# A change to a kernel

A Trainium2 kernel in Tile for eight cores. Each change is traced through the code before it is run; then its result is given, and at the end why.

## The inputs

From the reference program:

~~~python
D_MODEL = 1024
BATCH = 1
SEQ = 512
DEPTH = 1
S5_WIDTH = D_MODEL // 2
S5_GROUP_SIZE = 16
S5_GROUPS = S5_WIDTH // S5_GROUP_SIZE
S5_STATE = 64
S5_DT_MIN = 1e-3
S5_DT_MAX = 1e-1
POOL_WIDTH = D_MODEL // 2
POOL_WINDOWS = (2, 4, 8, 16)
POOL_GROUP_SIZE = POOL_WIDTH // len(POOL_WINDOWS)
ATTN_HEADS = 16
HEAD_DIM = 64
ATTN_WIDTH = ATTN_HEADS * HEAD_DIM
ATTN_PATTERNS = ((128, 1), (512, 4), (2048, 16))
ATTN_BLOCK = 64
N_BRANCHES = 3
IN_WIDTH = S5_WIDTH + POOL_WIDTH + 3 * ATTN_WIDTH + N_BRANCHES * D_MODEL
D_FF = 4 * D_MODEL
NORM_EPS = 1e-6
NEG_INF = -1e30
kernel_name = 'hybrid_s5_pool_dilated_attn_encoder'
_drawn_inputs = setup_float32
def setup_float32(seed: int = 0) -> dict:
    key = jax.random.key(0)
    ks = jax.random.split(key, 24)
    f32 = jnp.float32
    def nrm(k, shape, scale):
        return jax.random.normal(k, shape, f32) * scale
    G, N, P = S5_GROUPS, S5_STATE, S5_GROUP_SIZE
    n_idx = jnp.arange(N, dtype=f32)
    return {
        'x': nrm(ks[0], (BATCH, SEQ, D_MODEL), 1.0),
        'norm_mix': 1.0 + nrm(ks[1], (DEPTH, D_MODEL), 0.02),
        'w_in': nrm(ks[2], (DEPTH, D_MODEL, IN_WIDTH), D_MODEL ** -0.5),
        's5_lam_re': -0.5 + nrm(ks[3], (DEPTH, 2, G, N), 0.01),
        's5_lam_im': math.pi * n_idx + nrm(ks[4], (DEPTH, 2, G, N), 0.01),
        's5_log_dt': jax.random.uniform(ks[5], (DEPTH, 2, G), f32, math.log(S5_DT_MIN), math.log(S5_DT_MAX)),
        's5_b_re': nrm(ks[6], (DEPTH, 2, G, N, P), (2 * P) ** -0.5),
        's5_b_im': nrm(ks[7], (DEPTH, 2, G, N, P), (2 * P) ** -0.5),
        's5_c_re': nrm(ks[8], (DEPTH, 2, G, P, N), N ** -0.5),
        's5_c_im': nrm(ks[9], (DEPTH, 2, G, P, N), N ** -0.5),
        's5_d': nrm(ks[10], (DEPTH, S5_WIDTH), 1.0),
        's5_w_glu': nrm(ks[11], (DEPTH, S5_WIDTH, S5_WIDTH), S5_WIDTH ** -0.5),
        'pool_w': nrm(ks[12], (DEPTH, len(POOL_WINDOWS), POOL_GROUP_SIZE, POOL_GROUP_SIZE), POOL_GROUP_SIZE ** -0.5),
        'pool_scale': 1.0 + nrm(ks[13], (DEPTH, POOL_WIDTH), 0.1),
        'w_branch_s5': nrm(ks[14], (DEPTH, S5_WIDTH, D_MODEL), S5_WIDTH ** -0.5),
        'w_branch_pool': nrm(ks[15], (DEPTH, POOL_WIDTH, D_MODEL), POOL_WIDTH ** -0.5),
        'w_branch_attn': nrm(ks[16], (DEPTH, ATTN_WIDTH, D_MODEL), ATTN_WIDTH ** -0.5),
        'w_out': nrm(ks[17], (DEPTH, D_MODEL, D_MODEL), D_MODEL ** -0.5),
        'norm_mlp': 1.0 + nrm(ks[18], (DEPTH, D_MODEL), 0.02),
        'w_up': nrm(ks[19], (DEPTH, D_MODEL, D_FF), D_MODEL ** -0.5),
        'w_down': nrm(ks[20], (DEPTH, D_FF, D_MODEL), D_FF ** -0.5),
        'norm_final': 1.0 + nrm(ks[21], (D_MODEL,), 0.02),
    }
def setup_float32(seed=0):
    import zlib
    import numpy as np
    out = dict(_drawn_inputs(seed))
    spreads = {}
    factors = {'norm_mix': 4.517,
     's5_lam_re': 8.0,
     's5_b_re': 3.334,
     's5_b_im': 3.39,
     's5_c_re': 3.368,
     's5_c_im': 3.361,
     'norm_mlp': 3.419,
     'norm_final': 2.757}
    for name, (base, spread) in spreads.items():
        noise = np.random.default_rng([zlib.crc32(name.encode()), seed]).standard_normal(out[name].shape)
        drawn = base * np.exp(spread * noise) if base else spread * noise
        out[name] = jnp.asarray(drawn.astype(out[name].dtype))
    for name, factor in factors.items():
        out[name] = (out[name] * factor).astype(out[name].dtype)
    return out
def setup_inputs():
    return {k: jnp.asarray(v).astype(jnp.bfloat16) for k, v in setup_float32(0).items()}
~~~

## The kernel

This version passes the check below. Parts that the changes do not touch are left out, as marked.

~~~python
import math
import ml_dtypes
import numpy as np
import concourse.bass as bass
from concourse import mybir
F32 = mybir.dt.float32
BF = mybir.dt.bfloat16
AF = mybir.ActivationFunctionType
OP = mybir.AluOpType
DBG = False
L = 512
NEG = -1e30
MAGIC = 12582912.0
# ... lines 14 to 36 left out
    mult = (d <= 64) * 1.0 + ((d % 4 == 0) & (d <= 256)) + (d % 16 == 0)
# ... lines 38 to 47 left out
        hi = np.minimum(t + right + 1, L)
        lo = np.maximum(t - left, 0)
# ... lines 50 to 82 left out
def kernel(tc, ins, outs):
    nc = tc.nc
    V, S, G, T, SP = nc.vector, nc.scalar, nc.gpsimd, nc.tensor, nc.sync
    out = outs[0]
    tab_d = nc.inline_tensor(attn_tables(), name="attn_tab")
    pool_d = nc.inline_tensor(np.repeat(pool_tables(), 2, axis=0), name="pool_tab")
    bfc_d = nc.inline_tensor(bf_consts(), name="bf_consts")
    fc_d = nc.inline_tensor(f_consts(), name="f_consts")
    idn_d = nc.inline_tensor(np.eye(128).astype(ml_dtypes.bfloat16), name="idn")
    pid = SP.partition_id()
    pid_v = V.partition_id()
# ... lines 94 to 99 stand in the diff
        def ps(shape, dt=F32):
            return P.tile(shape, dt, tag="ps", name="ps")
        def ps2(shape, dt=F32):
            return P2.tile(shape, dt, tag="pv", name="pv")
        def dump(name, ap):
            if DBG:
                t = nc.dram_tensor("dbg_" + name, list(ap.shape), ap.dtype)
                SP.dma_start(out=t[:], in_=ap)
        def mm(o, l, r, st, sp, **kw):
            T.matmul(o, lhsT=l, rhs=r, start=st, stop=sp, **kw)
        xt = [B.tile([128, 1024], BF, name=f"xt{t}") for t in range(4)]
        idn = B.tile([128, 128], BF, name="idn")
        S.dma_start(out=idn[:], in_=idn_d[:])
# ... lines 113 to 116 left out
        for k, nm in ((0, "s5_lam_re"), (4, "s5_lam_im")):
# ... lines 118 to 125 left out
        G.dma_start(out=pk2[0:8, :], in_=ins["norm_mix"][0].rearrange("(a b) -> a b", b=128))
        fc = B.tile([128, 201], F32, name="fc")
        S.dma_start(out=fc[:], in_=fc_d[:])
# ... lines 129 to 132 left out
        G.dma_start(out=pk2[8:16, :], in_=ins["norm_mlp"][0].rearrange("(a b) -> a b", b=128))
        G.dma_start(
            out=pk2[17:21, :].rearrange("g (t p) -> g t p", p=16),
            in_=ins["s5_d"][0].rearrange("(g p) -> g p", p=16).unsqueeze(1).to_broadcast([4, 8, 16]),
        )
        bsb = B.tile([128, 2, 4, 16], BF, name="bsb")
        cnat = B.tile([64, 2, 128], BF, name="cnat")
        win = ins["w_in"][0].rearrange("(k p) c -> p k c", p=128)
        def load_w(nm, off, n, eng=SP):
            w = B.tile([128, 8, n], BF, name=nm)
# ... lines 143 to 150 stand in the diff
                in_=ins["s5_c_" + nm][0].rearrange("d g p n -> (g p) d n"),
            )
        for i, nm in enumerate(("re", "im")):
            for d in range(2):
                SP.dma_start(
# ... lines 156 to 162 stand in the diff
        cst2 = B.tile([128, 1392], BF, name="cst2")
        SP.dma_start(out=cst2[:], in_=bfc_d[:, 960:2352])
        wv = load_w("wv", pid * 128 + 3072, 128)
        Zc = bfc[:, 0:960].rearrange("p (g c) -> p g c", g=4)
        Yc = cst2[:, 0:896].rearrange("p (t c) -> p t c", t=8)
        Sc = cst2[:, 896:1136]
        mskF = cst2[:, 1136:1264]
        mskB = cst2[:, 1264:1392]
        pgrp = SP.snap(pid >> 1)
        wg = [load_w("wg2", pid * 128 + 6144, 128)]
        wp = load_w("wp", pgrp * 128 + 512, 128)
        ptab = B.tile([128, 4, 144], BF, name="ptab")
        SP.dma_start(out=ptab[:], in_=pool_d[bass.ds(pid, 1)].rearrange("g p j c -> p (g j) c"))
        pw = B.tile([128, 64], BF, name="pw")
        SP.dma_start(out=pw[:], in_=ins["pool_w"][0, 0])
        wg = [load_w(f"wg{b}", pid * 128 + 4096 + 1024 * b, 128) for b in range(2)] + wg
        wglu = B.tile([128, 4, 64], BF, name="wglu")
        SP.dma_start(out=wglu[:], in_=ins["s5_w_glu"][0].rearrange("(q s) c -> q s c", s=4))
        wat = B.tile([128, 8, 128], BF, name="wat")
        SP.dma_start(out=wat[:], in_=ins["w_branch_attn"][0].rearrange("(q s) c -> q s c", s=8))
        wpl = B.tile([128, 4, 128], BF, name="wpl")
        SP.dma_start(out=wpl[:], in_=ins["w_branch_pool"][0].rearrange("(q s) c -> q s c", s=4))
        ws5 = B.tile([128, 4, 128], BF, name="ws5")
        SP.dma_start(out=ws5[:], in_=ins["w_branch_s5"][0].rearrange("(q s) c -> q s c", s=4))
        wo = B.tile([128, 8, 128], BF, name="wo")
        SP.dma_start(out=wo[:], in_=ins["w_out"][0].rearrange("(q s) c -> q s c", s=8))
# ... lines 189 to 194 left out
        SP.dma_start(out=wu[:], in_=ins["w_up"][0].rearrange("(s p) c -> p s c", p=128))
        wd = B.tile([128, 4, 1024], BF, name="wd")
        SP.dma_start(out=wd[:], in_=ins["w_down"][0].rearrange("(s p) c -> p s c", p=128))
        gfin = B.tile([128, 256], BF, name="gfin")
        gf = ins["norm_final"][:].rearrange("(q f) -> q f", f=256)
        for q in range(4):
            SP.dma_start(out=gfin[32 * q : 32 * q + 32, :], in_=gf[q : q + 1, :].to_broadcast([32, 256]))
        yall = B.tile([128, 4, 512], BF, name="yall")
        ygall = B.tile([128, 4, 512], BF, name="ygall")
        plall = B.tile([128, 4, 512], BF, name="plall")
        atall = [B.tile([128, 8, 256], BF, name=f"atall{i}") for i in range(2)]
        mall = [B.tile([128, 8, 256], BF, name=f"mall{i}") for i in range(2)]
        hall = atall
# ... lines 208 to 214 stand in the diff
                if split:
                    n = cc.remote_dma_broadcast_einops(
                        o, i, remote_sem=s_, repeat="R (q s) f -> S (R q) s f", sizes={"s": split}
                    )
# ... lines 219 to 224 stand in the diff
            V.memset(nhalf[:], -0.5)
            ebase = B.tile([128, 4], F32, name="ebase")
# ... lines 227 to 237 stand in the diff
            gmix, gmlp = pf[:, 0:8], pf[:, 8:16]
            pscale = pf[0:64, 16:17]
            dcol = pf[:, 17:21]
            ssq = B.tile([128, 4], F32, name="ssq")
            rstd = B.tile([128, 4], F32, name="rstd")
            xn = [B.tile([128, 8, 256], BF, name=f"xn{i}") for i in range(2)]
            dgs = {}
            def x_stats(t, use_act):
                c = slice(t, t + 1)
                junk = W.tile([128, 1024], BF, name="junk")
                if use_act:
                    S.activation(junk[:], xt[t][:], AF.Square, accum_out=ssq[:, c])
                else:
                    V.tensor_tensor_reduce(
                        out=junk[:], in0=xt[t][:], in1=xt[t][:], scale=1.0, scalar=0.0,
                        op0=OP.mult, op1=OP.add, accum_out=ssq[:, c],
                    )
            def x_rstd(hh):
                c = slice(2 * hh, 2 * hh + 2)
                ms = W.tile([128, 2], F32, name="ms")
                V.tensor_scalar(ms[:], ssq[:, c], 1.0 / 1024, 1e-6, OP.mult, OP.add)
# ... lines 259 to 269 stand in the diff
                    t = 2 * hh + ti
                    hi, lo = dgs[t]
                    for k in range(8):
                        o = px[k // 2][:, k % 2, 128 * ti : 128 * ti + 128]
# ... lines 274 to 285 stand in the diff
                o = small(name, shape)
                (eng or V).tensor_tensor(o[:], a, b, op)
# ... lines 288 to 335 stand in the diff
            mg, mgi = small("mg", s9), small("mgi", s9)
            V.tensor_copy(mg[0:64, :, 0:8], Pw[0:64, :, 7::-1])
# ... lines 338 to 354 stand in the diff
                x1 = B.tile(sh, F32, name="x1" + name[0], tag="x1" + name[0])
                x2 = B.tile(sh, F32, name="x2" + name[0], tag="x2" + name[0])
                ab = a.unsqueeze(3).to_broadcast(sh)
                bb = b.unsqueeze(3).to_broadcast(sh)
                eng.tensor_tensor(x1[:], ab, mre.unsqueeze(2).to_broadcast(sh), OP.mult)
                eng.tensor_tensor(x2[:], bb, mim.unsqueeze(2).to_broadcast(sh), OP.mult)
                eng.tensor_tensor(o[:], x1[:], x2[:], op)
                return o
# ... lines 363 to 377 stand in the diff
            a1, a2 = tt("a1", c8, frb, OP.mult, s8), tt("a2", w8, fib, OP.mult, s8)
# ... lines 379 to 392 stand in the diff
            zz = []
            for i in range(2):
# ... lines 395 to 403 stand in the diff
                    for k in range(8):
                        mm(p[:, 256 * hh : 256 * hh + 256], w[:, k, :], xn[hh][:, k, :], k == 0, k == 7)
                return p
            def proj_tc(w):
                p = ps([128, 4, 128])
                for t in range(4):
                    for k in range(8):
# ... lines 411 to 416 stand in the diff
            S.activation(qT[:], proj_ct(wq, 128)[:], AF.Copy, scale=-0.125)
            up = ps([128, 4, 64])
            for g in range(4):
                for t in range(8):
# ... lines 421 to 518 stand in the diff
                    src[:].rearrange("p g c -> p (g c)"),
# ... lines 520 to 540 stand in the diff
                mm(yp[:, g, :], kt_[0][:, g, :], U[:, g, :], True, False)
                mm(yp[:, g, :], kt_[1][:, g, :], U[:, g, :], False, False)
# ... lines 543 to 629 stand in the diff
            e12 = []
            for hh in range(2):
                c = slice(256 * hh, 256 * hh + 256)
                p1, p2 = ps([128, 256]), ps([128, 256])
                for s in range(8):
                    mm(p2[:], wat[:, s, :], atall[hh][:, s, :], s == 0, s == 7)
# ... lines 636 to 638 left out
                e2 = W.tile([128, 256], F32, name="e2")
                V.scalar_tensor_tensor(e2[:], tgs[2][:, c], 1.0, p2[:], OP.add, OP.mult)
                V.scalar_tensor_tensor(e1[:], tgs[1][:, c], 1.0, p1[:], OP.add, OP.mult)
                V.tensor_tensor(e1[:], e1[:], e2[:], OP.add)
                e12.append(e1)
            for hh in range(2):
# ... lines 645 to 651 stand in the diff
                V.tensor_tensor(mg_[:], e0[:], e12[hh][:], OP.add)
                gather(mall[hh][:], mg_[:], 8)
            hb = [B.tile([128, 256], BF, name=f"hb{i}") for i in range(2)]
            for hh in range(2):
                hp = ps([128, 256])
# ... lines 657 to 662 left out
            def up_proj(hh):
                act = B.tile([128, 4, 2, 128], BF, name=f"act{hh}")
                for m in range(4):
# ... lines 666 to 670 left out
                    re_ = "f (S t p) -> f t S p"
                    for t in range(2):
                        V.tensor_tensor(
                            act[:, m, t, :].rearrange("f (S p) -> f S p", p=16),
                            rl[:].rearrange(re_, S=8, t=2)[:, t],
                            zp_[:].rearrange(re_, S=8, t=2)[:, t],
# ... lines 677 to 703 stand in the diff
                V.tensor_scalar(o[:], sp2[:], 1.0 / 1024, 1e-6, OP.mult, OP.add)
                return o
            own = {}
            def own_h(hh):
                ho = B.tile([128, 8, 32], BF, name=f"ho{hh}")
                V.tensor_copy(ho[:], hall[hh][:, :, bass.ds(pid_v * 32, 32)])
                hp = ps2([128, 256])
                for s in range(8):
                    q = s // 2
                    mm(
                        hp[32 * q : 32 * q + 32, 128 * (s % 2) : 128 * (s % 2) + 128],
                        ho[:, s, :], idn[:], True, True, tile_position=(0, 32 * q),
# ... lines 716 to 725 stand in the diff
                    for q in range(4):
                        o = 112 - (32 * q + 16 * t)
                        mm(
                            sp3[:], Sc[:, o : o + 128], rcv[hh][:, t, 256 * q : 256 * q + 256],
                            t == 0 and q == 0, t == 1 and q == 3,
# ... lines 731 to 738 stand in the diff
                ov = out[0, 256 * hh : 256 * hh + 256, :].rearrange("(S t) (q f) -> q t S f", S=8, q=4)
# ... lines 740 to 749 stand in the diff
~~~

## The check

Each version is built for the chip and then run in the instruction-level simulator with its race detector on. The run must end, and the outputs must be finite and agree with the reference within bounds. A version can fail by a data race, a semaphore race, a deadlock, NaN or inf, wrong values, a read of memory that it has not written, or a refusal by the build. The simulator fills memory that was never written with NaN and refuses most reads of bytes that still belong to an earlier tile. Tile gives a tile its slot at its first write; tiles of one tag take their slots in the order in which the code first writes them, while other ready work may be reordered; a deadlock over slots is found when the kernel is built.

## Change 1, to the kernel above

~~~diff
--- before.py
+++ after.py
@@ -94,6 +94,7 @@
     with (
         tc.sbuf_pool(name="big", bufs=1) as B,
         tc.sbuf_pool(name="work", bufs=2) as W,
+        tc.sbuf_pool(name="work3", bufs=3) as W3,
         tc.psum_pool(name="ps", bufs=6) as P,
         tc.psum_pool(name="pv", bufs=2) as P2,
     ):
@@ -143,8 +144,7 @@
             eng.dma_start(out=w[:], in_=win[:, :, bass.ds(off, n)])
             return w
         ws = load_w("ws", pid * 64, 64)
-        bfc = B.tile([128, 2352], BF, name="bfc")
-        SP.dma_start(out=bfc[0:64, 0:960], in_=bfc_d[0:64, 0:960])
+        wq = load_w("wq", pid * 128 + 1024, 128)
         for i, nm in enumerate(("re", "im")):
             SP.dma_start(
                 out=cnat[:, i, :].rearrange("q (d n) -> q d n", d=2),
@@ -156,7 +156,8 @@
                     out=bsb[64 * d : 64 * d + 64, i],
                     in_=ins["s5_b_" + nm][0, d].rearrange("g n p -> n g p"),
                 )
-        wq = load_w("wq", pid * 128 + 1024, 128)
+        bfc = B.tile([64, 960], BF, name="bfc")
+        SP.dma_start(out=bfc[:], in_=bfc_d[0:64, 0:960])
         wk = load_w("wk", pid * 128 + 2048, 128)
         tab = B.tile([128, 2, 896], F32, name="tab")
         SP.dma_start(out=tab[:], in_=tab_d[bass.ds(pid * 2, 2)].rearrange("h p c -> p h c"))
@@ -208,7 +209,8 @@
         rcv = [t[:].rearrange("q (t a) d -> q t (a d)", t=2) for t in mall]
         fin = [t[:].rearrange("p s (a f) -> p (s a) f", a=2) for t in (ygall, plall)]
         shared = [t[:] for t in [yall, ygall, plall] + atall + mall]
-        with tc.collective(replica_groups=[list(range(8))], shared_outs=shared, sems=13) as cc:
+        order = {e.engine for e in (T, V, S, G)}
+        with tc.manual_schedule(engines=order), tc.collective(replica_groups=[list(range(8))], shared_outs=shared, sems=13) as cc:
             sem = list(cc.sems)
             def gather(o, i, split=0):
                 s_ = sem.pop(0)
@@ -219,6 +221,16 @@
                 else:
                     n = cc.remote_dma_broadcast_einops(o, i, remote_sem=s_, repeat="R p f -> S p R f")
                 cc.wait_inc(s_, n, acquire=[o])
+            def gather2(o, i):
+                s_ = sem.pop(0)
+                n = 0
+                for th_ in range(2):
+                    n += cc.remote_dma_broadcast_einops(
+                        o[:, :, 256 * th_ : 256 * th_ + 256], i[64 * th_ : 64 * th_ + 64, :],
+                        remote_sem=s_, repeat="R (q s) f -> S (R q) s f", sizes={"s": 4},
+                    )
+                cc.wait_inc(s_, n, acquire=[o[:]])
+            jx = B.tile([128, 2], F32, name="jx")
             zer = B.tile([128, 512], BF, name="zer")
             V.memset(zer[:], 0.0)
             nhalf = B.tile([128, 2], F32, name="nhalf")
@@ -227,11 +239,11 @@
             V.memset(ebase[:], math.e)
             Pw = B.tile([128, 4, 9], F32, name="Pw")
             V.memset(Pw[:, :, 0:1], 1.0)
+            S.activation(jx[:], nhalf[:], AF.Sin)
             def warm(n):
                 wp_ = ps2([128, 512])
                 for _ in range(n):
                     mm(wp_[:], zer[:, 0:128], zer[:], True, True)
-            warm(13)
             pf1 = B.tile([128, 12], F32, name="pf1")
             pf = B.tile([128, 21], F32, name="pf")
             lr, li, ld = pf1[:, 0:4], pf1[:, 4:8], pf1[:, 8:12]
@@ -259,11 +271,15 @@
                 G.tensor_tensor(rstd[:, c], ms[:], nhalf[:], OP.pow)
             def x_diag(t):
                 c = slice(t, t + 1)
-                hi = W.tile([128, 128], BF, name="hi")
+                hi = B.tile([128, 128], BF, name=f"hi{t}")
                 V.tensor_scalar(hi[:], idn[:], rstd[:, c], None, OP.mult)
-                lo = W.tile([128, 128], BF, name="lo")
-                V.scalar_tensor_tensor(lo[:], idn[:], rstd[:, c], hi[:], OP.mult, OP.subtract)
-                dgs[t] = (hi, lo)
+                dgs[t] = hi
+            def x_diag_lo(t):
+                c = slice(t, t + 1)
+                lo = B.tile([128, 128], BF, name=f"lo{t}")
+                V.scalar_tensor_tensor(lo[:], idn[:], rstd[:, c], dgs[t][:], OP.mult, OP.subtract)
+                dgs[t] = (dgs[t], lo)
+            pxs = {}
             def x_tr(hh):
                 px = [ps([128, 2, 256]) for _ in range(4)]
                 for ti in range(2):
@@ -274,12 +290,13 @@
                         xk = xt[t][:, 128 * k : 128 * k + 128]
                         mm(o, xk, hi[:], True, False)
                         mm(o, xk, lo[:], False, True)
-                for k in range(8):
-                    src = px[k // 2][:, k % 2, :]
-                    if (k // 2) % 2 and k != 7:
-                        V.tensor_scalar(xn[hh][:, k, :], src, gmix[:, k : k + 1], None, OP.mult)
-                    else:
-                        S.activation(xn[hh][:, k, :], src, AF.Copy, scale=gmix[:, k : k + 1])
+                pxs[hh] = px
+            def x_evac(hh, k, act):
+                src = pxs[hh][k // 2][:, k % 2, :]
+                if act:
+                    S.activation(xn[hh][:, k, :], src, AF.Copy, scale=gmix[:, k : k + 1])
+                else:
+                    V.tensor_scalar(xn[hh][:, k, :], src, gmix[:, k : k + 1], None, OP.mult)
             def small(name, shape=(128, 4)):
                 return B.tile(list(shape), F32, name=name)
             def tt(name, a, b, op, shape=(128, 4), eng=None):
@@ -288,48 +305,70 @@
                 return o
             X = fc[:, 0:73]
             s9, s8 = (128, 4, 9), (128, 4, 8)
+            def phase_ops(nm, n, Xs):
+                a = small("an" + nm, (128, 2, 4, n))
+                r = small("rn" + nm, (128, 2, 4, n))
+                def p1():
+                    V.tensor_tensor(
+                        a[:, 0],
+                        Xs.unsqueeze(1).to_broadcast([128, 4, n]),
+                        th[:].unsqueeze(2).to_broadcast([128, 4, n]),
+                        OP.mult,
+                    )
+                    V.tensor_scalar(a[:, 1], a[:, 0], 0.25, None, OP.add)
+                    V.tensor_scalar(r[:], a[:], MAGIC, None, OP.add)
+                    V.scalar_tensor_tensor(a[:], r[:], MAGIC, a[:], OP.subtract, OP.subtract)
+                def p2():
+                    o = small("sc" + nm, (128, 2, 4, n))
+                    S.activation(o[:], a[:], AF.Sin, scale=-2 * math.pi)
+                    return o[:, 0], o[:, 1]
+                return p1, p2
+            warm(9)
             x_stats(0, False)
             x_stats(1, False)
-            x_rstd(0)
             x_stats(2, True)
             pkp = ps2([128, 12], BF)
             T.transpose(pkp[:], pk[:], idn[0:12, 0:12])
             V.tensor_copy(pf1[:], pkp[:])
             dt_ = small("dt_")
             G.tensor_tensor(dt_[:], ebase[:], ld, OP.pow)
+            x_rstd(0)
             pkp2 = ps2([128, 21], BF)
             T.transpose(pkp2[:], pk2[:], idn[0:21, 0:21])
             V.tensor_copy(pf[:], pkp2[:])
-            x_diag(0)
-            x_diag(1)
-            th = small("th")
-            V.scalar_tensor_tensor(th[:], li, 1.0 / (2 * math.pi), dt_[:], OP.mult, OP.mult)
-            lrd = tt("lrd", lr, dt_[:], OP.mult)
-            G.tensor_tensor(Pw[:, :, 1], ebase[:], lrd[:], OP.pow)
-            def phases(nm, n, Xs):
-                a = small("an" + nm, (128, 2, 4, n))
-                V.tensor_tensor(
-                    a[:, 0],
-                    Xs.unsqueeze(1).to_broadcast([128, 4, n]),
-                    th[:].unsqueeze(2).to_broadcast([128, 4, n]),
-                    OP.mult,
-                )
-                V.tensor_scalar(a[:, 1], a[:, 0], 0.25, None, OP.add)
-                r = small("rn" + nm, (128, 2, 4, n))
-                V.tensor_scalar(r[:], a[:], MAGIC, None, OP.add)
-                V.scalar_tensor_tensor(a[:], r[:], MAGIC, a[:], OP.subtract, OP.subtract)
-                o = small("sc" + nm, (128, 2, 4, n))
-                S.activation(o[:], a[:], AF.Sin, scale=-2 * math.pi)
-                return o[:, 0], o[:, 1]
-            sn, cs = phases("s", 9, X[:, 0:9])
-            x_stats(3, True)
-            x_rstd(1)
+            warm(13)
+            psh = B.tile([64, 1], F32, name="psh")
+            V.tensor_scalar(psh[:], pscale, 0.5, None, OP.mult)
             d1 = tt("d1", lr, lr, OP.mult)
             d2 = tt("d2", li, li, OP.mult)
             den = tt("den", d1[:], d2[:], OP.add)
             rden = small("rden")
             V.reciprocal(rden[:], den[:])
+            lrd = tt("lrd", lr, dt_[:], OP.mult)
+            th = small("th")
+            V.scalar_tensor_tensor(th[:], li, 1.0 / (2 * math.pi), dt_[:], OP.mult, OP.mult)
+            G.tensor_tensor(Pw[:, :, 1], ebase[:], lrd[:], OP.pow)
+            angS, sinS = phase_ops("s", 9, X[:, 0:9])
+            angL, sinL = phase_ops("l", 64, X[:, 9:73])
+            x_diag(0)
+            x_diag(1)
+            x_diag_lo(0)
+            x_diag_lo(1)
+            x_stats(3, True)
+            x_rstd(1)
+            ddg = B.tile([128, 4, 128], BF, name="ddg")
+            for g in range(4):
+                S.activation(ddg[:, g, :], idn[:], AF.Copy, scale=dcol[:, g : g + 1])
+            angS()
+            sn, cs = sinS()
             x_tr(0)
+            x_diag(2)
+            x_diag(3)
+            x_diag_lo(2)
+            x_diag_lo(3)
+            cps = ps2([128, 2, 64], BF)
+            for i in range(2):
+                T.transpose(cps[:, i, :], cnat[:, i, :], idn[0:64, 0:64])
             V.tensor_tensor(Pw[:, :, 2], Pw[:, :, 1], Pw[:, :, 1], OP.mult)
             V.tensor_tensor(Pw[:, :, 3:5], Pw[:, :, 1:3], Pw[:, :, 2:3].to_broadcast([128, 4, 2]), OP.mult)
             V.tensor_tensor(Pw[:, :, 5:9], Pw[:, :, 1:5], Pw[:, :, 4:5].to_broadcast([128, 4, 4]), OP.mult)
@@ -338,17 +377,15 @@
             V.tensor_copy(mg[64:128, :, 0:8], Pw[64:128, :, 0:8])
             V.tensor_copy(mg[:, :, 8], Pw[:, :, 1])
             V.reciprocal(mgi[:], mg[:])
-            x_diag(2)
-            x_diag(3)
-            cw = tt("cw", mg[:], cs, OP.mult, s9)
-            sw = tt("sw", mg[:], sn, OP.mult, s9)
             gam = tt("gam", mgi[:], cs, OP.mult, s9, G)
             dlt = tt("dlt", mgi[:], sn, OP.mult, s9, G)
-            cps = ps2([128, 2, 64], BF)
-            for i in range(2):
-                T.transpose(cps[:, i, :], cnat[:, i, :], idn[0:64, 0:64])
             csb = B.tile([128, 2, 4, 16], F32, name="csb")
+            for k in range(4):
+                x_evac(0, k, True)
             S.copy(csb[:].rearrange("p i g q -> p i (g q)"), cps[:])
+            for k in range(4, 8):
+                x_evac(0, k, True)
+            x_tr(1)
             def expand(eng, name, a, b, mre, mim, op):
                 o = B.tile([128, 4, 8, 16], BF, name=name)
                 sh = [128, 4, 8, 16]
@@ -363,15 +400,21 @@
             br, bi = bsb[:, 0], bsb[:, 1]
             cr, ci = csb[:, 0], csb[:, 1]
             g8, d8 = gam[:, :, 0:8], dlt[:, :, 0:8]
+            vre = expand(G, "vre", g8, d8, cr, ci, OP.add)
+            vim = expand(G, "vim", d8, g8, cr, ci, OP.subtract)
+            cw = tt("cw", mg[:], cs, OP.mult, s9)
+            sw = tt("sw", mg[:], sn, OP.mult, s9)
             ar1 = small("ar1")
             V.tensor_scalar(ar1[:], cw[:, :, 8], 1.0, None, OP.subtract)
             ai = sw[:, :, 8]
-            f1 = tt("f1", ar1[:], lr, OP.mult)
             f2 = tt("f2", ai, li, OP.mult)
             f3 = tt("f3", ai, lr, OP.mult)
+            f1 = tt("f1", ar1[:], lr, OP.mult)
             f4_ = tt("f4", ar1[:], li, OP.mult)
-            fr = tt("fr", tt("fr0", f1[:], f2[:], OP.add)[:], rden[:], OP.mult)
-            fi = tt("fi", tt("fi0", f3[:], f4_[:], OP.subtract)[:], rden[:], OP.mult)
+            fr0 = tt("fr0", f1[:], f2[:], OP.add)
+            fi0 = tt("fi0", f3[:], f4_[:], OP.subtract)
+            fr = tt("fr", fr0[:], rden[:], OP.mult)
+            fi = tt("fi", fi0[:], rden[:], OP.mult)
             frb = fr[:].unsqueeze(2).to_broadcast([128, 4, 8])
             fib = fi[:].unsqueeze(2).to_broadcast([128, 4, 8])
             c8, w8 = cw[:, :, 0:8], sw[:, :, 0:8]
@@ -379,14 +422,13 @@
             b1, b2 = tt("b1", c8, fib, OP.mult, s8), tt("b2", w8, frb, OP.mult, s8)
             al = tt("al", a1[:], a2[:], OP.subtract, s8)
             be = tt("be", b1[:], b2[:], OP.add, s8)
-            vre = expand(G, "vre", g8, d8, cr, ci, OP.add)
-            vim = expand(G, "vim", d8, g8, cr, ci, OP.subtract)
-            x_tr(1)
+            for k in range(6):
+                x_evac(1, k, True)
             wre = expand(V, "wre", al[:], be[:], br, bi, OP.subtract)
+            x_evac(1, 6, False)
+            x_evac(1, 7, False)
             wim = expand(V, "wim", be[:], al[:], br, bi, OP.add)
-            snR, csR = phases("l", 64, X[:, 9:73])
-            jx = small("jx", (128, 1))
-            S.activation(jx[:], nhalf[:, 0:1], AF.Exp)
+            angL()
             rhoT = B.tile([128, 4, 64], F32, name="rhoT")
             G.tensor_copy(rhoT[:], Pw[:, :, 8:9].to_broadcast([128, 4, 64]))
             G.memset(rhoT[:, :, 63:64], 0.0)
@@ -395,9 +437,6 @@
                 z = B.tile([128, 257], F32, name=f"z{i}")
                 G.memset(z[:, 0:1], 0.0)
                 zz.append(z)
-            ddg = B.tile([128, 4, 128], BF, name="ddg")
-            for g in range(4):
-                G.tensor_scalar(ddg[:, g, :], idn[:], dcol[:, g : g + 1], None, OP.mult)
             def proj_ct(w, n):
                 p = ps([n, 512])
                 for hh in range(2):
@@ -411,6 +450,66 @@
                         c = slice(128 * (t % 2), 128 * (t % 2) + 128)
                         mm(p[:, t, :], xn[t // 2][:, k, c], w[:, k, :], k == 0, k == 7)
                 return p
+            tgs = [None] * 3
+            def gate(b):
+                tg = small(f"tg{b}", (128, 512))
+                S.activation(tg[:], proj_ct(wg[b], 128)[:], AF.Tanh, scale=0.5)
+                tgs[b] = tg
+            mx = B.tile([128, 8], F32, name="mx")
+            rs = B.tile([128, 8], F32, name="rs")
+            yat = [B.tile([128, 256], BF, name=f"yat{i}") for i in range(2)]
+            at = {}
+            def hr(i):
+                return slice(64 * (i % 2), 64 * (i % 2) + 64)
+            def a_qk(I):
+                for h in range(2):
+                    i = 2 * I + h
+                    sp_ = ps([128, 512])
+                    mm(sp_[:], qT[hr(i), 128 * I : 128 * I + 128], kT[hr(i), :], True, True)
+                    at["s", i] = sp_
+            def a_max(i):
+                I, h = i // 2, i % 2
+                sb = W3.tile([128, 512], F32, name="sb")
+                V.tensor_tensor_reduce(
+                    out=sb[:], in0=at["s", i][:], in1=tab[:, h, 384 - 128 * I : 896 - 128 * I],
+                    scale=1.0, scalar=3e38, op0=OP.add, op1=OP.min, accum_out=mx[:, i : i + 1],
+                )
+                at["b", i] = sb
+            def a_exp(i):
+                pb = W3.tile([128, 512], BF, name="pb")
+                S.activation(
+                    pb[:], at["b", i][:], AF.Exp, scale=-1.0, bias=mx[:, i : i + 1], accum_out=rs[:, i : i + 1]
+                )
+                at["p", i] = pb
+            def a_diag(i):
+                dg = W3.tile([128, 128], BF, name="dg")
+                rr = W3.tile([128, 1], F32, name="rr")
+                V.reciprocal(rr[:], rs[:, i : i + 1])
+                G.tensor_scalar(dg[:], idn[:], rr[:], None, OP.mult)
+                at["d", i] = dg
+            def a_tr(i):
+                pt = ps([128, 4, 128])
+                for k in range(4):
+                    mm(pt[:, k, :], at["p", i][:, 128 * k : 128 * k + 128], at["d", i][:], True, True)
+                at["q", i] = pt
+            def a_cp(i, act):
+                pts = W3.tile([128, 4, 128], BF, name="pts")
+                if act:
+                    S.copy(pts[:], at["q", i][:])
+                else:
+                    V.tensor_copy(pts[:], at["q", i][:])
+                at["t", i] = pts
+            def a_pv(I):
+                pv = ps2([128, 128])
+                for k in range(4):
+                    for i in (2 * I, 2 * I + 1):
+                        mm(pv[hr(i), :], vs[:, k, hr(i)], at["t", i][:, k, :], k == 0, k == 3)
+                hh = I // 2
+                S.activation(yat[hh][:, 128 * (I % 2) : 128 * (I % 2) + 128], pv[:], AF.Copy, scale=0.5)
+                if I % 2:
+                    gather(atall[hh][:], yat[hh][:], 8)
+            s4 = [128, 4, 64]
+            s24 = [128, 2, 4, 64]
             uT = B.tile([64, 8, 64], BF, name="uT")
             S.copy(uT[:], proj_ct(ws, 64)[:].rearrange("p (c t) -> p t c", t=8))
             qT = B.tile([128, 512], BF, name="qT")
@@ -421,98 +520,48 @@
                     mm(up[:, g, :], Zc[0:64, g, 112 - 16 * t : 240 - 16 * t], uT[:, t, :], t == 0, t == 7)
             U = B.tile([128, 4, 64], BF, name="U")
             S.copy(U[:], up[:])
-            mx = B.tile([128, 8], F32, name="mx")
-            rs = B.tile([128, 8], F32, name="rs")
-            yat = [B.tile([128, 256], BF, name=f"yat{i}") for i in range(2)]
-            at = {}
-            def hr(i):
-                return slice(64 * (i % 2), 64 * (i % 2) + 64)
-            def a_qk(i):
-                I = i // 2
-                sp_ = ps([128, 512])
-                mm(sp_[:], qT[hr(i), 128 * I : 128 * I + 128], kT[hr(i), :], True, True)
-                at["s", i] = sp_
-            def a_max(i):
-                I, h = i // 2, i % 2
-                sb = W.tile([128, 512], F32, name="sb")
-                V.tensor_tensor_reduce(
-                    out=sb[:], in0=at["s", i][:], in1=tab[:, h, 384 - 128 * I : 896 - 128 * I],
-                    scale=1.0, scalar=3e38, op0=OP.add, op1=OP.min, accum_out=mx[:, i : i + 1],
-                )
-                pb = W.tile([128, 512], BF, name="pb")
-                S.activation(
-                    pb[:], sb[:], AF.Exp, scale=-1.0, bias=mx[:, i : i + 1], accum_out=rs[:, i : i + 1]
-                )
-                at["p", i] = pb
-            def a_diag(i):
-                dg = W.tile([128, 128], BF, name="dg")
-                rr = W.tile([128, 1], F32, name="rr")
-                V.reciprocal(rr[:], rs[:, i : i + 1])
-                V.tensor_scalar(dg[:], idn[:], rr[:], None, OP.mult)
-                at["d", i] = dg
-            def a_tr(i):
-                pt = ps([128, 4, 128])
-                for k in range(4):
-                    mm(pt[:, k, :], at["p", i][:, 128 * k : 128 * k + 128], at["d", i][:], True, True)
-                pts = W.tile([128, 4, 128], BF, name="pts")
-                S.copy(pts[:], pt[:])
-                at["t", i] = pts
-            def a_pv(i):
-                I = i // 2
-                if i % 2 == 0:
-                    at["v", I] = ps2([128, 128])
-                pv = at["v", I]
-                for k in range(4):
-                    mm(pv[hr(i), :], vs[:, k, hr(i)], at["t", i][:, k, :], k == 0, k == 3)
-                if i % 2:
-                    hh = I // 2
-                    S.activation(yat[hh][:, 128 * (I % 2) : 128 * (I % 2) + 128], pv[:], AF.Copy, scale=0.5)
-                    if I % 2:
-                        gather(atall[hh][:], yat[hh][:], 8)
             wt = B.tile([128, 2, 4, 128], BF, name="wt")
-            wtp = ps([128, 2, 4, 128], BF)
             for i, w in enumerate((wre, wim)):
+                wtp = ps([128, 4, 128], BF)
                 for g in range(4):
-                    T.transpose(wtp[:, i, g, :], w[:, g].rearrange("p j q -> p (j q)"), idn[:])
-            S.copy(wt[:], wtp[:])
-            kps = []
-            for d in range(2):
-                kp = ps([128, 4, 128])
-                r = slice(64 * d, 64 * d + 64)
+                    T.transpose(wtp[:, g, :], w[:, g].rearrange("p j q -> p (j q)"), idn[:])
+                S.copy(wt[:, i], wtp[:])
+            snR, csR = sinL()
+            S.activation(jx[:], nhalf[:], AF.Exp)
+            vv = ps([128, 2, 4, 64])
+            for i in range(2):
                 for g in range(4):
-                    for i, (w, v) in enumerate(((wre, vre), (wim, vim))):
+                    mm(vv[0:64, i, g, :], wt[:, i, g, 0:64], U[:, g, :], True, True)
+                    mm(vv[64:128, i, g, :], wt[:, i, g, 64:128], U[:, g, ::-1], True, True)
+            kps = [ps([128, 4, 128]) for _ in range(2)]
+            for g in range(4):
+                for i, (w, v) in enumerate(((wre, vre), (wim, vim))):
+                    for d in range(2):
+                        r = slice(64 * d, 64 * d + 64)
                         mm(
-                            kp[:, g, :],
+                            kps[d][:, g, :],
                             w[r, g].rearrange("p j q -> p (j q)"),
                             v[r, g].rearrange("p j q -> p (j q)"),
                             i == 0,
                             i == 1,
                         )
-                kps.append(kp)
-            vv = ps([128, 2, 4, 64])
-            for i in range(2):
-                for g in range(4):
-                    mm(vv[0:64, i, g, :], wt[:, i, g, 0:64], U[:, g, :], True, True)
-                    mm(vv[64:128, i, g, :], wt[:, i, g, 64:128], U[:, g, ::-1], True, True)
-            s4 = [128, 4, 64]
-            s24 = [128, 2, 4, 64]
-            kt_ = []
-            for d, msk in ((0, mskF), (1, mskB)):
-                k_ = B.tile([128, 4, 128], BF, name=f"kt{d}")
-                V.tensor_tensor(k_[:], kps[d][:], msk.unsqueeze(1).to_broadcast([128, 4, 128]), OP.mult)
-                kt_.append(k_)
-            rA, rB = small("rA", s24), small("rB", s24)
+            kraw = B.tile([128, 4, 128], BF, name="kraw")
+            S.copy(kraw[:], kps[0][:])
+            kt_ = [B.tile([128, 4, 128], BF, name=f"kt{d}") for d in range(2)]
+            G.tensor_tensor(kt_[0][:], kraw[:], mskF.unsqueeze(1).to_broadcast([128, 4, 128]), OP.mult)
+            rA = B.tile(s24, F32, name="rA", tag="x1w")
+            rB = B.tile(s24, F32, name="rB", tag="x2w")
             V.tensor_tensor(rA[:], vv[:], csR.unsqueeze(1).to_broadcast(s24), OP.mult)
             V.tensor_tensor(rB[:], vv[:], snR.unsqueeze(1).to_broadcast(s24), OP.mult)
+            ir, ii = small("ir", s4), small("ii", s4)
+            V.tensor_tensor(ir[:], rA[:, 0], rB[:, 1], OP.add)
+            V.tensor_tensor(ii[:], rA[:, 1], rB[:, 0], OP.subtract)
             kT = B.tile([128, 512], BF, name="kT")
             S.copy(kT[:], proj_ct(wk, 128)[:])
             a_qk(0)
-            a_qk(1)
             vs = B.tile([128, 4, 128], BF, name="vs")
             S.copy(vs[:], proj_tc(wv)[:])
-            ir, ii = small("ir", s4), small("ii", s4)
-            V.tensor_tensor(ir[:], rA[:, 0], rB[:, 1], OP.add)
-            V.tensor_tensor(ii[:], rA[:, 1], rB[:, 0], OP.subtract)
+            zv = [z[:, 0:256].rearrange("p (g c) -> p g c", g=4) for z in zz]
             for z, src in zip(zz, (ir, ii)):
                 V.tensor_tensor_scan(
                     z[:, 1:257],
@@ -520,21 +569,18 @@
                     rhoT[:].rearrange("p g c -> p (g c)"),
                     0.0, OP.add, OP.mult,
                 )
-            zv = [z[:, 0:256].rearrange("p (g c) -> p g c", g=4) for z in zz]
             n1, n2, n3, n4 = (small(f"n{i}", s4) for i in range(1, 5))
             G.tensor_tensor(n1[:], zv[0], csR, OP.mult)
             G.tensor_tensor(n4[:], zv[0], snR, OP.mult)
+            V.tensor_tensor(kt_[1][:], kps[1][:], mskB.unsqueeze(1).to_broadcast([128, 4, 128]), OP.mult)
             V.tensor_tensor(n2[:], zv[1], snR, OP.mult)
             V.tensor_tensor(n3[:], zv[1], csR, OP.mult)
-            a_max(0)
             hre, him = B.tile(s4, BF, name="hre"), B.tile(s4, BF, name="him")
             for o, a, b, op in ((hre, n1, n2, OP.subtract), (him, n3, n4, OP.add)):
                 V.tensor_tensor(o[0:64], a[0:64], b[0:64], op)
                 V.tensor_tensor(o[64:128, :, ::-1], a[64:128], b[64:128], op)
-            a_qk(2)
-            a_diag(0)
-            a_max(1)
-            a_tr(0)
+            gate(2)
+            a_max(0)
             yp = ps2([128, 4, 64])
             fl = lambda v, g: v[:, g].rearrange("p j q -> p (j q)")
             for g in range(4):
@@ -543,87 +589,100 @@
                 mm(yp[:, g, :], ddg[:, g, :], U[:, g, :], False, False)
                 mm(yp[:, g, :], fl(vre, g), hre[:, g, :], False, False)
                 mm(yp[:, g, :], fl(vim, g), him[:, g, :], False, True)
+            a_qk(1)
             ypf = yp[:].rearrange("p g c -> p (g c)")
             g1 = small("g1", (128, 256))
             g2 = small("g2", (128, 256))
             S.activation(g1[:], ypf, AF.Square, scale=math.sqrt(0.044715))
             V.scalar_tensor_tensor(g2[:], g1[:], 1.0, ypf, OP.add, OP.mult)
+            a_max(1)
+            a_exp(0)
+            a_diag(0)
             S.activation(g1[:], g2[:], AF.Tanh, scale=math.sqrt(2 / math.pi))
-            a_pv(0)
-            a_max(2)
             y2p = B.tile([128, 4, 64], BF, name="y2p")
             V.scalar_tensor_tensor(y2p[:].rearrange("p g c -> p (g c)"), g1[:], 1.0, ypf, OP.add, OP.mult)
+            a_exp(1)
             a_diag(1)
+            pup = proj_tc(wp)
+            a_max(2)
+            yT = ps([128, 4, 64])
+            for t in range(4):
+                for g in range(4):
+                    for th_ in range(2):
+                        mm(
+                            yT[64 * th_ : 64 * th_ + 64, t, :],
+                            Yc[:, 4 * th_ + t, 48 - 16 * g : 112 - 16 * g],
+                            y2p[:, g, :], g == 0, g == 3,
+                        )
+            y2 = B.tile([128, 256], BF, name="y2")
+            S.activation(y2[:], yT[:].rearrange("p t c -> p (t c)"), AF.Copy, scale=0.125)
+            gather2(yall, y2)
+            a_max(3)
+            a_exp(2)
+            a_diag(2)
+            a_qk(2)
+            a_tr(0)
             a_tr(1)
+            a_cp(0, True)
+            a_cp(1, False)
+            a_max(4)
+            a_exp(3)
+            a_diag(3)
+            pu = B.tile([128, 4, 128], BF, name="pu")
+            V.tensor_copy(pu[:], pup[:])
+            a_pv(0)
+            a_tr(2)
+            a_cp(2, True)
+            a_max(5)
             a_qk(3)
-            yT = ps([64, 8, 64])
-            for t in range(8):
-                for g in range(4):
-                    mm(yT[:, t, :], Yc[:, t, 48 - 16 * g : 112 - 16 * g], y2p[:, g, :], g == 0, g == 3)
-            y2 = B.tile([64, 512], BF, name="y2")
-            S.activation(y2[:], yT[:].rearrange("p t c -> p (t c)"), AF.Copy, scale=0.125)
-            gather(yall[:], y2[:], 4)
-            tgs = [None] * 3
-            def gate(b):
-                tg = small(f"tg{b}", (128, 512))
-                S.activation(tg[:], proj_ct(wg[b], 128)[:], AF.Tanh, scale=0.5)
-                tgs[b] = tg
+            a_exp(4)
+            a_diag(4)
+            a_tr(3)
+            a_cp(3, False)
+            a_max(6)
+            a_exp(5)
+            a_diag(5)
             a_pv(1)
-            a_diag(2)
-            a_max(3)
-            a_qk(4)
-            a_tr(2)
-            a_max(4)
-            gate(2)
-            a_pv(2)
-            a_diag(3)
-            a_tr(3)
-            a_pv(3)
-            a_qk(5)
-            a_max(5)
-            zp = ps([64, 512])
+            zp = ps([128, 256])
             for s in range(4):
-                mm(zp[:], wglu[:, s, :], yall[:, s, :], s == 0, s == 3)
-            tz = small("tz", (64, 512))
+                for th_ in range(2):
+                    mm(
+                        zp[64 * th_ : 64 * th_ + 64, :], wglu[:, s, :],
+                        yall[:, s, 256 * th_ : 256 * th_ + 256], s == 0, s == 3,
+                    )
+            tz = small("tz", (128, 256))
             S.activation(tz[:], zp[:], AF.Tanh, scale=2.0)
-            a_diag(4)
+            yg = B.tile([128, 256], BF, name="yg")
+            V.scalar_tensor_tensor(yg[:], tz[:], 1.0, y2[:], OP.add, OP.mult)
+            gather2(ygall, yg)
             a_tr(4)
-            a_qk(6)
-            yg = B.tile([64, 64, 8], BF, name="yg")
-            V.scalar_tensor_tensor(
-                yg[:].rearrange("p c t -> p t c"),
-                tz[:].rearrange("p (t c) -> p t c", t=8), 1.0,
-                y2[:].rearrange("p (t c) -> p t c", t=8), OP.add, OP.mult,
-            )
-            gather(ygall[:], yg[:].rearrange("p c t -> p (c t)"), 4)
-            a_max(6)
-            a_pv(4)
-            a_diag(5)
+            a_cp(4, True)
+            a_max(7)
+            a_exp(6)
+            a_diag(6)
             a_tr(5)
-            a_qk(7)
-            a_max(7)
-            a_pv(5)
-            pu = B.tile([128, 4, 128], BF, name="pu")
-            S.copy(pu[:], proj_tc(wp)[:])
-            a_diag(6)
-            a_tr(6)
+            a_cp(5, False)
+            a_exp(7)
             a_diag(7)
-            a_tr(7)
-            a_pv(6)
-            a_pv(7)
             pp = ps([128, 512])
-            mm(pp[:], pu[:, 0, :], zer[:], True, False)
+            mm(pp[:], zer[:, 0:128], zer[:], True, False)
             for j in range(4):
                 a, b = PB[j]
                 mm(pp[:, a:b], pu[:, j, :], ptab[:, j, 0 : b - a], False, j == 3)
             pm = B.tile([128, 512], BF, name="pm")
             V.tensor_copy(pm[:], pp[:])
-            gate(1)
+            a_pv(2)
+            a_tr(6)
+            a_cp(6, True)
+            a_tr(7)
+            a_cp(7, False)
             pq = ps([64, 512])
             mm(pq[:], pw[:], pm[:], True, True)
             ypl = B.tile([64, 512], BF, name="ypl")
-            V.tensor_scalar(ypl[:], pq[:], pscale, 0.5, OP.mult, OP.mult)
+            S.activation(ypl[:], pq[:], AF.Copy, scale=psh[:])
             gather(plall[:], ypl[:], 4)
+            a_pv(3)
+            gate(1)
             gate(0)
             for s in range(8):
                 V.tensor_scalar(wu[:, s, :], wu[:, s, :], gmlp[:, s : s + 1], None, OP.mult)
@@ -645,7 +704,11 @@
                 c = slice(256 * hh, 256 * hh + 256)
                 p0 = ps([128, 256])
                 for s in range(4):
-                    mm(p0[:], ws5[:, s, :], ygall[:, s, c], s == 0, s == 3)
+                    mm(
+                        p0[:], ws5[:, s, :],
+                        ygall[:, s, :].rearrange("p (t c) -> p c t", t=8)[:, 32 * hh : 32 * hh + 32, :],
+                        s == 0, s == 3,
+                    )
                 e0 = W.tile([128, 256], F32, name="e0")
                 V.scalar_tensor_tensor(e0[:], tgs[0][:, c], 1.0, p0[:], OP.add, OP.mult)
                 mg_ = B.tile([128, 256], BF, name=f"merged{hh}")
@@ -677,27 +740,31 @@
                             OP.mult,
                         )
                 return act
-            def down_proj(hh, act):
-                part = B.tile([128, 2, 1024], BF, name=f"part{hh}")
-                for t in range(2):
-                    for e in range(2):
-                        dp = ps([128, 512])
-                        for m in range(4):
-                            mm(dp[:], act[:, m, t, :], wd[:, m, 512 * e : 512 * e + 512], m == 0, m == 3)
-                        if e:
-                            V.tensor_copy(part[:, t, 512 * e : 512 * e + 512], dp[:])
-                        else:
-                            S.copy(part[:, t, 512 * e : 512 * e + 512], dp[:])
+            parts = {}
+            def down_group(hh, act, t, e):
+                if hh not in parts:
+                    parts[hh] = B.tile([128, 2, 1024], BF, name=f"part{hh}")
+                dp = ps([128, 512])
+                for m in range(4):
+                    mm(dp[:], act[:, m, t, :], wd[:, m, 512 * e : 512 * e + 512], m == 0, m == 3)
+                o = parts[hh][:, t, 512 * e : 512 * e + 512]
+                if e:
+                    V.tensor_copy(o, dp[:])
+                else:
+                    S.copy(o, dp[:])
+            def exchange(hh):
                 s_ = sem.pop(0)
                 n = cc.remote_dma_broadcast_einops(
-                    rcv[hh].rearrange("q t d -> q (t d)"), part[:].rearrange("q t d -> q (t d)"),
+                    rcv[hh].rearrange("q t d -> q (t d)"), parts[hh][:].rearrange("q t d -> q (t d)"),
                     remote_sem=s_, rearrange="R (S p) f -> S (R p) f", sizes={"p": 16},
                 )
                 cc.wait_inc(s_, n, acquire=[rcv[hh]])
-            def tok_ms(src, nm):
+            def sq_sum(src):
                 q1 = W.tile([128, 1], F32, name="q1")
                 jk = W.tile([128, 256], F32, name="jk")
                 S.activation(jk[:], src, AF.Square, accum_out=q1[:])
+                return q1
+            def tok_ms(q1, nm):
                 sp2 = ps2([128, 1])
                 mm(sp2[:], fc[:, 73:201], q1[:], True, True)
                 o = B.tile([128, 1], F32, name=nm)
@@ -716,10 +783,12 @@
                     )
                 hs = B.tile([128, 256], F32, name=f"hs{hh}")
                 S.copy(hs[:], hp[:])
+                own[hh] = [hs, sq_sum(hs[:])]
+            def own_r2(hh):
                 r2 = B.tile([128, 1], F32, name=f"r2{hh}")
-                V.reciprocal(r2[:], tok_ms(hs[:], f"o1{hh}")[:])
-                own[hh] = (hs, r2)
-            def finish(hh):
+                V.reciprocal(r2[:], tok_ms(own[hh][1], f"o1{hh}")[:])
+                own[hh][1] = r2
+            def finish_a(hh):
                 hs, r2 = own[hh]
                 sp3 = ps([128, 256])
                 for t in range(2):
@@ -731,8 +800,11 @@
                         )
                 hf = W.tile([128, 256], F32, name="hf")
                 V.scalar_tensor_tensor(hf[:], sp3[:], r2[:], hs[:], OP.mult, OP.add)
+                own[hh] = (hf, sq_sum(hf[:]))
+            def finish_b(hh):
+                hf, q1 = own[hh]
                 r3 = W.tile([128, 1], F32, name="r3")
-                G.tensor_tensor(r3[:], tok_ms(hf[:], f"o2{hh}")[:], nhalf[:, 0:1], OP.pow)
+                G.tensor_tensor(r3[:], tok_ms(q1, f"o2{hh}")[:], nhalf[:, 0:1], OP.pow)
                 of = B.tile([128, 256], BF, name=f"of{hh}")
                 V.scalar_tensor_tensor(of[:], hf[:], r3[:], gfin[:], OP.mult, OP.mult)
                 gather(fin[hh], of[:])
@@ -740,10 +812,21 @@
                 for q in range(4):
                     (SP, S)[q % 2].dma_start(out=ov[q], in_=fin[hh][32 * q : 32 * q + 32])
             act0 = up_proj(0)
-            down_proj(0, act0)
+            own_h(0)
+            for t in range(2):
+                for e in range(2):
+                    down_group(0, act0, t, e)
+            exchange(0)
+            own_r2(0)
             act1 = up_proj(1)
-            own_h(0)
-            finish(0)
-            down_proj(1, act1)
             own_h(1)
-            finish(1)
+            finish_a(0)
+            down_group(1, act1, 0, 0)
+            down_group(1, act1, 0, 1)
+            finish_b(0)
+            own_r2(1)
+            down_group(1, act1, 1, 0)
+            down_group(1, act1, 1, 1)
+            exchange(1)
+            finish_a(1)
+            finish_b(1)
~~~

### Trace

1. Hunks, in order.
 - Pools: new `W3`, 3 slots per tag.
 - Loads: `wq` is issued earlier; `bfc` shrinks to [64, 960].
 - Collective: `manual_schedule` for T, V, S, G; new `gather2` with two broadcasts on one semaphore; `jx` is [128, 2].
 - Norm: `hi{t}`, `lo{t}` in `B`; `x_tr` split from `x_evac`.
 - Setup: `phases` becomes `phase_ops`; `psh` is new; `ddg`, `cps`, `warm` move.
 - `cw`/`sw`, `f1` to `fi` and `vre`/`vim` are reordered.
 - Attention helpers are redefined, with `sb`, `pb`, `dg`, `rr`, `pts` in `W3`.
 - S5: two `wtp` tiles, interleaved `kps`, `kraw`, and `rA`/`rB` under tags `x1w`/`x2w`.
 - `yT`, `y2`, `zp`, `tz`, `yg` become 128-partition tiles; `pp` is opened by zeros; `ypl` moves to S.
 - `p0` reads `ygall` permuted.
 - Tail: `down_proj` becomes `down_group` and `exchange`; `own_h` and `finish` are split.

2. `bfc` is now `B.tile([64, 960])`, filled by `bfc_d[0:64, 0:960]`. Its view is `bfc[:, 0:960].rearrange("p (g c) -> p g c", g=4)`, so c is 240. The printed read is `Zc[0:64, g, 112 - 16 * t : 240 - 16 * t]`: t=0 gives 112:240, t=7 gives 0:128. All inside written bytes.

3. Is anything used before it is written under a fixed order? `x_diag_lo(0)` and `(1)` stand before `x_tr(0)`, and `(2)`, `(3)` before `x_tr(1)`, so `hi, lo = dgs[t]` unpacks a tuple. `x_rstd(1)` precedes `x_diag(2)`. `th` is written before `angS()`; `angL()` before `sinL()`; `sinL()` before `rA`. `gam` takes `cs` from `sinS()`, and `vre` takes `csb`, copied from `cps` before. `pf` is copied before `psh`, `ddg` and every `x_evac`. `qT`, `kT` and `vs` are bound before the helpers that close over them run. Each read has an earlier writer.

4. PSUM tag `ps`, 6 slots. T now runs in order, so could a first write wait on a release that stands later? `x_tr(0)` holds four tiles. The eight `x_evac(0, ...)` calls precede `x_tr(1)`, so its third tile takes the slot of the first tile after k=0 and k=1. All `x_evac(1, ...)` precede `proj_ct(ws, 64)`.
 Numbering from there: ws 1, wq 2, `up` 3, `wtp` 4 and 5, `vv` 6, `kps` 7 and 8, kT 9, s0 and s1 10 and 11, vs 12, gate(2) 13, s2 and s3 14 and 15, `pup` 16, `yT` 17, s4 and s5 18 and 19, `a_tr(0)` and `a_tr(1)` 20 and 21, `a_tr(2)` 22, s6 and s7 23 and 24, `a_tr(3)` 25.
 Tile 14 against tile 8: `kt_[1]` reads `kps[1]` before `a_qk(1)`. Tile 16 against 10: `a_max(0)` came before. Tile 21 against 15: `a_max(3)` came before. Tile 22 against 16: `V.tensor_copy(pu[:], pup[:])` precedes `a_tr(2)`. Tile 25 against 19: `a_max(5)` came before. The peak is at `a_tr(1)`: 16, 18, 19, 20, 21 are live, five of six. Later tiles are evacuated soon after they are filled. No cycle, whether slots rotate or any free one is taken.

5. Tag `pv`, 2 slots: `warm(9)`, `pkp`, `pkp2`, `warm(13)`, `cps`, `yp`, then `a_pv(0..3)`. The `csb` copy precedes `yp`; `y2p`, the last reader of `yp`, precedes `a_pv(0)`. In the tail `hp` is copied before the next `sp2`. This closes too.

6. `W3`, 3 slots. `sb`: `a_max(3)` needs slot 0, read by `a_exp(0)` earlier; `a_max(5)` needs `a_exp(2)`, earlier; `a_max(7)` needs `a_exp(4)`, earlier. `pb` and `dg`: `a_exp(3)` and `a_diag(3)` need `a_tr(0)`, which stands above; `a_exp(5)` needs `a_tr(2)`; `a_exp(7)` needs `a_tr(4)`, all above. `pts`: `a_cp(3)` and `a_cp(4)` need `a_pv(0)`, `a_cp(5)` needs `a_pv(1)`, `a_cp(7)` needs `a_pv(2)`, which stands before `a_tr(6)`. No slot cycle.

7. Do interleaved groups clear each other's bits? The Trainium skill's PSUM page has `first_mm` clear one bank over only the quadrants written. `a_pv` alternates `hr(i)`, partitions 0-63 and 64-127; `zp` and `yT` alternate halves 64*th_. Those are different quadrants, so sums survive. `kps[0]` and `kps[1]` are separate tiles, and row tile 0-63 writes only the first, 64-127 only the second, so the same page's row-tile collision does not arise.

8. Layout of `yT`: `Yc[:, 4 * th_ + t, ...]` with t in 0..3 puts time residue 4*th_+t in half th_. `gather2` sends rows 64*th_ on to columns 256*th_, so `yall` columns are (t of 8, c of 64), as before. `zp` half th_ reads the same 256 columns, and `yg` multiplies aligned `tz` and `y2`. `ygall` now holds (t c), and `p0` views it as `"p (t c) -> p c t"` with c from 32*hh: first element c=0, t=0 is token 0; c=31, t=7 is token 255; hh=1 starts at token 256. This matches `tgs[0][:, c]`. The moving pattern is [128, 32, 8], 256 columns in one bank.

9. `gather2` posts on `s_` twice and waits once for the summed `n`. Could one broadcast satisfy it? The total needs both, and no intermediate value is waited for, so the DMA page's warning about partial counts is met. Semaphores: yall, ygall, plall, two atall, two mall, two exchanges and two fin make 11; lines 657 to 662, with any use for `hall`, are left out, but no call is added to the count of 13.

10. Buffer reuse across cores: `fin[0]` is `ygall`. A peer sends `of0` only after `rcv[0]` holds every core's part. On each core T orders both `p0` loops before `down_group(0, ...)`, so `ygall` is no longer read. `rcv[0]` overlays `mall[0]`: peers send only after gathered `hall[0]`, which follows the reader's own `hp`.

11. Tail slots: `q1` in `W` has 2 slots. `own_h(0)`, then `own_r2(0)` reads it; `own_h(1)`; `finish_a(0)` takes the first slot again, already read; `own_r2(1)` and `finish_b(0)` read before `finish_a(1)`. S issues the output DMA of half 0 and may wait for `fin[0]`, but every core reaches `finish_b(0)` without needing later S work, so no cross-core cycle follows.

12. Operand legality: G touches only `kraw`, `mskF`, `idn`, `rr`, all SBUF. `kt_[1]` and `rA` have one PSUM input each. `ypl` uses an ACTIVATE copy with a [64, 1] pointer scale, which the skill's ScalarE page permits, and `psh` already carries the 0.5. `rA`, 2*4*64*4 = 2048 bytes, fits `x1w`, 4*8*16*4 = 2048, free after `wim` on V. Space: `W3` adds 13152 bytes while the old `W` tags, `bfc`, `rA`/`rB`, `y2`, `yg`, `tz` give back more than the other additions, so growth is not a concern.

13. No fault found. The riskiest new access is the permuted read of `ygall` after the split broadcast; it closes on `cc.wait_inc(s_, n, acquire=[o[:]])` and the index walk in step 8. The riskiest ordering, tile 22 on the slot of `pup`, closes on the `pu` copy placed ahead of it. Residual doubt lies in how the builder treats the sliced destination and the 3-D moving operand. The forecast is a pass.

Verdict before the run: it passes the check (chance of passing: 85 in 100).

### Result

The version passed the check.

## Why change 1 passed

A near version was refused by the build:

~~~text
AssertionError: tensor_scalar on nc.gpsimd: op0=divide and op1=bypass must each be one of bypass, add, subtract, mult, max, min, is_equal, is_gt, is_ge, is_le, is_lt, the Pool engine's TENSOR_SCALAR op set (neuron-cc: NCC_IXCG966 "Instruction engine check failed (Pool)"; a bit-vector op pair is a Vector-engine-only form there, NCC_IBIR766). not_equal and the bit-vector ops run on nc.vector.tensor_scalar; divide, pow, mod and abs_max on neither engine's tensor_scalar
~~~

From that version to this one:

~~~diff
--- before.py
+++ after.py
@@ -484,5 +484,7 @@
             def a_diag(i):
                 dg = W3.tile([128, 128], BF, name="dg")
-                G.tensor_scalar(dg[:], idn[:], rs[:, i : i + 1], None, OP.divide)
+                rr = W3.tile([128, 1], F32, name="rr")
+                V.reciprocal(rr[:], rs[:, i : i + 1])
+                G.tensor_scalar(dg[:], idn[:], rr[:], None, OP.mult)
                 at["d", i] = dg
             def a_tr(i):
@@ -548,5 +550,6 @@
             kt_ = [B.tile([128, 4, 128], BF, name=f"kt{d}") for d in range(2)]
             G.tensor_tensor(kt_[0][:], kraw[:], mskF.unsqueeze(1).to_broadcast([128, 4, 128]), OP.mult)
-            rA, rB = small("rA", s24), small("rB", s24)
+            rA = B.tile(s24, F32, name="rA", tag="x1w")
+            rB = B.tile(s24, F32, name="rB", tag="x2w")
             V.tensor_tensor(rA[:], vv[:], csR.unsqueeze(1).to_broadcast(s24), OP.mult)
             V.tensor_tensor(rB[:], vv[:], snR.unsqueeze(1).to_broadcast(s24), OP.mult)
~~~

The change moves the scaling of `idn` in `a_diag` from V to G. The place that could most easily have broken is the ALU operation handed to the Pool engine. The message decides the case: Pool's TENSOR_SCALAR accepts only a listed op set, which contains `mult` and not `divide`. It adds that divide runs on neither engine's `tensor_scalar`.

The passing lines are `V.reciprocal(rr[:], rs[:, i : i + 1])` followed by `G.tensor_scalar(dg[:], idn[:], rr[:], None, OP.mult)`. The reciprocal stays on the Vector engine, and Pool receives only a multiply on SBUF operands. The near version had `G.tensor_scalar(dg[:], idn[:], rs[:, i : i + 1], None, OP.divide)`, exactly the `op0=divide and op1=bypass` of the message. The old kernel also took the reciprocal and multiplied, both on V.

`rr` has three slots in `W3`, and its writer `V.reciprocal` precedes its reader inside each `a_diag(i)`.

The second hunk, which puts `rA` and `rB` on the tags `x1w` and `x2w`, does not touch the refused line. The refusal says nothing about the rest of the near version. The split broadcast, slot order and semaphore totals are borne out by this version's pass, at the build and in the simulator. Its behaviour on a chip is not run.

The trace in hindsight. The forecast was right. Step 12 comes nearest the cause: it checks where Pool's operands live, but never whether `OP.mult` is in Pool's set.

Its words "G touches only `kraw`, `mskF`, `idn`, `rr`" are false: G also runs `G.tensor_tensor(n1[:], zv[0], csR, OP.mult)`, the `vre` and `vim` expansions, the `gam` and `dlt` products and several `OP.pow` ops. The printed operands of these are SBUF tiles too.

Other numbers recount: `W3` is 3 × (2048 + 1024 + 256 + 32 + 1024) = 13152 bytes. Step 9's words that `gather2` "waits once" are not exact: `cc.wait_inc` executes no wait there, it declares the count, and this core's later accesses to the buffer in `acquire=` wait for it. Steps 9 and 10 lean on left-out lines for the `hall` gathers. The pass settles step 13's doubts about the sliced destination and the 3-D moving operand, in the simulator.

To carry over. When a change moves a `tensor_scalar` from the Vector engine to Pool, check its ALU op against Pool's allowed set as well as the memory of its operands; here the divide became a reciprocal on the Vector engine followed by a multiply on Pool.
